# A change to a kernel

A Trainium2 kernel in raw Bass. Each change is traced through the code before it is run; then its result is given, and at the end why.

## The inputs

From the reference program:

~~~python
D_MODEL = 1024
BATCH = 1
SEQ = 256
DEPTH = 2
CHUNK = 64
Q_BLOCK = 128
CONV_DIM = D_MODEL // 2
CONV_WIDTH = 3
HG_HEADS = 4
HG_DK = 128
HG_DV = (D_MODEL // 2) // HG_HEADS
HG_FDIM = HG_HEADS * HG_DK
HG_WIDTH = HG_HEADS * HG_DV
SB_HEADS = 16
SB_HEAD_DIM = D_MODEL // SB_HEADS
SB_WIDTH = SB_HEADS * SB_HEAD_DIM
D_FF = 4 * D_MODEL
N_EVEN = (DEPTH + 1) // 2
N_ODD = DEPTH // 2
AB_IN = 3 * CONV_DIM + 2 * HG_FDIM + 2 * HG_WIDTH
AB_MIX = CONV_DIM + HG_WIDTH
AB_SPLITS = [CONV_DIM, 2 * CONV_DIM, 3 * CONV_DIM,
             3 * CONV_DIM + HG_FDIM, 3 * CONV_DIM + 2 * HG_FDIM,
             3 * CONV_DIM + 2 * HG_FDIM + HG_WIDTH]
EPS = 1e-6
SSM_GROUP = 16
N_GROUPS = D_MODEL // SSM_GROUP
SSM_STATE = 64
N_HEADS = 16
HEAD_DIM = D_MODEL // N_HEADS
ATTN_DIM = N_HEADS * HEAD_DIM
D_FF_2 = 4 * D_MODEL
N_A_LAYERS = DEPTH // 2
N_B_LAYERS = DEPTH - N_A_LAYERS
RMS_EPS = 1e-6
DT_MIN = 1e-3
DT_MAX = 1e-1
_drawn_inputs = setup_inputs
def setup_inputs(seed=0):
    out = dict(first_inputs(seed))
    for name, value in second_inputs(seed + 1).items():
        if name != "x":
            out[name + "_2"] = value
    return out
def setup_inputs(seed=0):
    import zlib
    import numpy as np
    out = dict(_drawn_inputs(seed))
    spreads = {}
    factors = {'norm_mix': 4.422,
     'norm_mlp': 20.273,
     'hg_norm': 64.0,
     'lb_logits': 6.332,
     'q_norm': 200.0,
     'k_norm': 200.0,
     'mix_norm_2': 60.011,
     'ssm_log_dt_2': 27.096,
     'ssm_a_re_2': 64.0,
     'ssm_a_im_2': 24.896,
     'ssm_b_re_2': 36.504,
     'ssm_b_im_2': 34.632,
     'ssm_c_re_2': 35.336,
     'ssm_c_im_2': 35.848,
     'kv_norm_2': 57.532,
     'mlp_norm_2': 31.239,
     'w_qkv': 5.119,
     'w_out_c': 5.06,
     'b_f_2': 7.678}
    for name, (base, spread) in spreads.items():
        noise = np.random.default_rng([zlib.crc32(name.encode()), seed]).standard_normal(out[name].shape)
        drawn = base * np.exp(spread * noise) if base else spread * noise
        out[name] = __import__('jax').numpy.asarray(drawn.astype(out[name].dtype))
    for name, factor in factors.items():
        out[name] = (out[name] * factor).astype(out[name].dtype)
    return out
~~~

## The kernel

This version passes the check below. Parts that the changes do not touch are left out, as marked.

~~~python
from contextlib import ExitStack
import numpy as np
import concourse.bass as bass
from concourse import mybir
F32 = mybir.dt.float32
F32R = mybir.dt.float32r
I32 = mybir.dt.int32
ALU = mybir.AluOpType
ACT = mybir.ActivationFunctionType
AX = mybir.AxisListType
P = 128
D = 1024
# ... lines 13 to 65 left out
def write(nc, p, out, table):
    ctx = ExitStack()
    with ctx:
# ... lines 69 to 139 left out
        act_mlp = signal("scalar_mlp_step")
        act_mix = signal("scalar_mixer_step")
        w_used = signal("w_used")
        ada_read = signal("ada_stage_read")
        ada_col = signal("ada_columns")
        ada_sum = signal("ada_half_summed")
        pe_norm = signal("tensor_norm_sum")
        h_free = signal("split_tile_used")
        pe_mix = signal("tensor_mixer_step")
        sgn, nsgn = small[:, 40:41], small[:, 41:42]
        u0, vt0 = carve(24 * S, NB * 512)
        u0 = u0.rearrange("p (m t) -> p m t", m=24)
        vt0 = vt0.rearrange("p (b n) -> p b n", b=NB)
        u1, vt1, work1 = carve(16 * S, NB * D, ARENA - 16 * S - NB * D)
        qk1 = u1.rearrange("p (m t) -> p m t", m=16)
        vt1 = vt1.rearrange("p (b n) -> p b n", b=NB)
        xn = arena[:, 20480:20480 + KT * S].rearrange("p (k t) -> p k t", k=KT)
        u2, vt2, fox_f, work2 = carve(16 * S, NB * D, 1024, ARENA - 16 * S - NB * D - 1024)
        qk2 = u2.rearrange("p (m t) -> p m t", m=16)
        vt2 = vt2.rearrange("p (b n) -> p b n", b=NB)
        squares0 = arena[:, 0:KT * S].rearrange("p (k t) -> p k t", k=KT)
        masks = [arena[:, ARENA - 1024 + n * P:ARENA - 1024 + (n + 1) * P] for n in range(8)]
        adaf = ada[:].rearrange("p s n -> p (s n)")
        squares_ssm = adaf[:, 2048:4096].rearrange("p (k t) -> p k t", k=KT)
        def pool_constants():
            pool.memset(ident[:], 0.0)
            pool.memset(blk[:], 0.0)
            pool.memset(eps16[:], EPS / 16)
            pool.memset(jt[:], 0.0)
            pool.memset(ones[:], 1.0 / D)
            pool.memset(ones_h[:], 1.0 / P)
            pool.memset(eps[:], EPS)
            pool.memset(one[:], 1.0)
            pool.memset(halfpi[:], float(np.pi / 2)).then_inc(*pool_step.mark())
            pool.wait_ge(*pool_step.last())
            pool.affine_select(out=ident[:], in_=ident[:], compare_op=ALU.not_equal, fill=1.0, base=0,
                               pattern=[[-1, P]], channel_multiplier=1)
            pool.affine_select(out=jt[:], in_=jt[:], compare_op=ALU.not_equal, fill=-1.0, base=-64,
                               pattern=[[-1, P]], channel_multiplier=1).then_inc(*pool_step.mark())
            pool.wait_ge(*pool_step.last())
            pool.affine_select(out=jt[:], in_=jt[:], compare_op=ALU.not_equal, fill=1.0, base=64,
                               pattern=[[-1, P]], channel_multiplier=1).then_inc(*pool_step.mark())
            pool.wait_ge(*pool_step.last())
            pool.memset(blk[0:64, 0:64], 1.0 / HD).then_inc(*pool_step.mark())
            pool.wait_ge(*pool_step.last())
            pool.memset(blk[64:128, 64:128], 1.0 / HD).then_inc(*consts.mark())
            pool.wait_ge(*consts.last())
        def pool_masks():
            pool.memset(arena[:, ARENA - 1024:ARENA], 0.0).then_inc(*pool_step.mark())
            for lev in range(7):
                c = 2 ** lev
                view = masks[lev].rearrange("p (n a c) -> p n a c", a=2, c=c)
                pool.wait_ge(*pool_step.last())
                pool.memset(view[:, :, 1, :], 1.0).then_inc(*pool_step.mark())
            for lev in range(7):
                c = 2 ** lev
                n = P // (2 * c)
                view = masks[lev].rearrange("p (n r) -> p n r", n=n)
                pool.wait_ge(*pool_step.last())
                pool.affine_select(out=view, in_=view, compare_op=ALU.is_ge, fill=0.0, base=0,
                                   pattern=[[-2 * c, n], [0, 2 * c]],
                                   channel_multiplier=1).then_inc(*pool_step.mark())
                pool.wait_ge(*pool_step.last())
                pool.affine_select(out=view, in_=view, compare_op=ALU.is_ge, fill=0.0, base=c - 1,
                                   pattern=[[2 * c, n], [0, 2 * c]],
                                   channel_multiplier=-1).then_inc(*pool_step.mark())
            pool.wait_ge(*consts.last())
            pool.tensor_copy(masks[7], ident[:]).then_inc(*pool_step.mark("masks"))
        xa_flat = xa[:].rearrange("p k t -> p (k t)")
        def ada_slot(g, kh):
            if g < START_GROUPS:
# ... lines 211 to 217 stand in the diff
            return t, ada_here[n % 3], n // 3 + 1
        def ada_load(queue, n):
            g, kh = START_GROUPS + n // 2, n % 2
            t, here, _ = ada_slot(g, kh)
            src = p["ada"][4 * g:4 * g + 4, :, kh * 512:(kh + 1) * 512].rearrange("a p n -> p a n")
            queue.dma_start(t.rearrange("p (a n) -> p a n", a=4), src).then_inc(here, 16)
        def pe_group(g, row_bank=7):
            if g >= START_GROUPS + 1:
                pe.wait_ge(*ada_row.at(g - 1))
            for kh in range(2):
                t, here, n = ada_slot(g, kh)
                t = t.rearrange("p (a k n) -> p a k n", a=4, k=4)
                pe.wait_ge(here, 16 * n)
                for k in range(4):
                    for a in range(4):
                        m = pe.matmul(PS[32 * a:32 * a + 32, row_bank * 512:row_bank * 512 + P],
                                      cpad[:, 4 * kh + k, :], t[:, a, k, :], start=kh == 0 and k == 0,
                                      stop=kh == 1 and k == 3, skip_group_check=True, tile_position=(0, 32 * a))
                m.then_inc(*ada_read.mark(2 * (g - START_GROUPS) + kh))
        def act_rows(g, row_bank=7):
            act.wait_ge(*ada_read.at(2 * (g - START_GROUPS) + 1))
            if g >= 4:
                act.wait_ge(*ada_col.at(g - 4))
            act.activation(ada_rows[:, g % 4, :], bank(row_bank, P), ACT.Copy).then_inc(*ada_row.mark(g))
            for n in (2 * (g - START_GROUPS) + 3, 2 * (g - START_GROUPS) + 4):
                if g >= START_GROUPS and n < 40:
                    ada_load(act, n)
        def pe_columns(g, at=ADA_COLS):
            pe.wait_ge(*ada_row.at(g))
            pe.matmul(PS[:, at + 4 * g:at + 4 * g + 4], ada_rows[:, g % 4, :], ident[:, 0:97:32],
                      start=True, stop=True, skip_group_check=True).then_inc(*ada_col.mark(g))
        def ada_total(g):
            return ada_rows[:].rearrange("p a n -> p (a n)") if g % 2 else arena[:, 22528:23040]
        def vec_ada_add(g, k):
            kh = k // 4
            t, here, n = ada_slot(g, kh)
            rows = t.rearrange("p (a k n) -> p a k n", a=4, k=4)[:, :, k % 4, :]
            total = ada_total(g).rearrange("p (a n) -> p a n", a=4)
            c_k = cpad[:, k, 0:1]
            if k % 4 == 0:
                vec.wait_ge(here, 16 * n)
            if k == 0:
                vec.wait_ge(*ada_col.at(max(g - 2, 9)))
                m = vec.tensor_scalar(total, rows, c_k, None, ALU.mult)
            else:
                vec.wait_ge(*ada_sum.last())
                m = vec.scalar_tensor_tensor(total, rows, c_k, total, ALU.mult, ALU.add)
            m.then_inc(*(ada_sum.mark(2 * (g - START_GROUPS) + kh) if k % 4 == 3 else ada_sum.mark()))
        def vec_ada(c, part):
            for n in sums_at(c, part):
                vec_ada_add(10 + n // 8, n % 8)
        def pe_total_columns(g, at=ADA_COLS):
            pe.wait_ge(*ada_sum.at(2 * (g - START_GROUPS) + 1))
            for a in range(4):
                m = pe.matmul(PS[:, at + 4 * g + a:at + 4 * g + a + 1], ada_total(g)[:, a * P:(a + 1) * P],
# ... lines 273 to 287 stand in the diff
            vec.tensor_tensor(mod[:, a0:a1], PS[:, at + a0:at + a1], par["ada_b"][:, a0:a1],
                              ALU.add).then_inc(*vec_mod.mark(a1))
            vec.wait_ge(*vec_mod.last())
        def vec_gain(j, g, scale_cols):
            vec.scalar_tensor_tensor(gain[:], scale_cols, 1.0, g, ALU.add, ALU.mult).then_inc(
                *vec_norm.mark(j, "gain"))
            vec.wait_ge(*vec_norm.last())
        def act_prep(q):
            s = q % 2
            act.wait_ge(w_here[s], 16 * (q // 2 + 1))
            if q >= 2:
                act.wait_ge(*w_used.at(q - 2))
            for h in range(2):
                c = slice(h * 1024, (h + 1) * 1024)
                act.activation(whi[s][:, c], stage[s][:, c], ACT.Copy).then_inc(*w_hi.mark(q, h))
        def vec_prep(q):
            s = q % 2
            for h in range(2):
                c = slice(h * 1024, (h + 1) * 1024)
                vec.wait_ge(*w_hi.at(q, h))
                vec.tensor_tensor(wlo[s][:, c], stage[s][:, c], whi[s][:, c].bitcast(F32),
                                  ALU.subtract).then_inc(*w_lo.mark(q, h))
        def pe_up(q, o_of, token_major=False, wide=False, first=None, apart=False, norm=None, free=False):
            s = q % 2
            wh = whi[s][:].rearrange("p (k n) -> p k n", k=KT)
            wl = wlo[s][:].rearrange("p (k n) -> p k n", k=KT)
            h_hi, h_lo = (hh_wide, hl_wide) if wide else (hh, hl)
            def product(t, w, a, k, start, stop):
                c = slice(t * P, (t + 1) * P)
                if token_major:
                    return pe.matmul(o_of(t), a[:, k, c], w[:, k, :], start=start, stop=stop,
                                     skip_group_check=True)
                return pe.matmul(o_of(t), w[:, k, c], a[:, k, :], start=start, stop=stop, skip_group_check=True)
            if first is not None:
                hi_of, lo_of = first
                for k in range(KT):
                    if k % 4 == 0:
                        pe.wait_ge(*w_lo.at(q, k // 4))
                    pe.wait_ge(*hi_of(k))
                    for t in range(2):
                        product(t, wh, h_hi, k, k == 0 and (t == 0 or apart), False)
                        product(t, wl, h_hi, k, False, False)
                if norm is not None:
                    pe_strips(norm)
                for k in range(KT):
                    pe.wait_ge(*lo_of(k))
                    for t in range(2):
                        m = product(t, wh, h_lo, k, False, k == KT - 1)
                m.then_inc(*w_used.mark(q))
                if norm is not None:
                    pe_sum(norm)
                return
            for t in range(2):
                for k in range(KT):
                    if t == 0 and k % 4 == 0:
                        pe.wait_ge(*w_hi.at(q, k // 4))
                    product(t, wh, h_hi, k, k == 0, False)
                    product(t, wh, h_lo, k, False, False)
                for k in range(KT):
                    if t == 0 and k % 4 == 0:
                        pe.wait_ge(*w_lo.at(q, k // 4))
                    m = product(t, wl, h_hi, k, False, k == KT - 1)
                    if t == 1 and free and k < KT - 1:
                        m.then_inc(*h_free.mark(q, k))
            m.then_inc(*w_used.mark(q))
        def half_bank(q, b=0):
            return lambda t: PS[:, (b + q % 2) * 512 + t * S:(b + q % 2) * 512 + (t + 1) * S]
        def pe_gemm(q0, n, evacuated, token_major=False, first=None, norm=None, after=None, free=False,
                    banks=None):
            for i in range(n):
                q = q0 + i
# ... lines 359 to 362 left out
                if after is not None and i in after:
                    after[i]()
        def act_copies(q0, n, dst, token_major=False, scale=None, before_last=None):
            for i in range(n):
                q = q0 + i
                act_prep(q + 1)
                if i == n - 1 and before_last is not None:
                    before_last()
                act.wait_ge(*w_used.at(q))
                if scale is not None:
# ... lines 373 to 379 left out
        def vec_scaled(q0, n, dst, scale=None, before=None, after=None, b=0):
            for i in range(n):
                q = q0 + i
                vec_prep(q + 1)
                if before is not None and i in before:
# ... lines 385 to 387 left out
                if scale is None:
# ... lines 389 to 392 left out
                if after is not None and i in after:
                    after[i]()
        def vec_residual(q0, j, gate, g):
            for i in range(4):
# ... lines 397 to 401 left out
                for t in range(2):
                    tile = 2 * i + t
                    c = gate[:, tile:tile + 1] if gate is not None else one[:]
# ... lines 405 to 409 left out
        def act_residual(q0, j, g, n=4, between=None):
            per = KT // n
            for i in range(n):
                act_prep(q0 + i + 1)
                if between is not None and i in between:
                    between[i]()
# ... lines 416 to 435 left out
        def act_tile_hi(j, k, g, behind=None):
            act.wait_ge(*vec_norm.at(j, "x", k))
            if behind is not None:
# ... lines 439 to 471 left out
        def act_part(j):
            b = SUM_BANK[j] * 512
            act.wait_ge(*pe_norm.at(j, "strips"))
            act.activation(rstd[:], PS[:, b:b + S], ACT.Copy).then_inc(*act_norm.mark(j, "part"))
        def pe_sum(j):
            b = SUM_BANK[j] * 512 + S
            pe.wait_ge(*act_norm.at(j, "part"))
# ... lines 479 to 512 left out
        def pe_mlp(l, j, between=None):
# ... lines 514 to 518 left out
                    pe.wait_ge(*vec_mlp.at(l, c - 2, "evacuated"))
                width = S + 2 if l < 2 else S
                def out_of(t):
                    b, o = up_bank(l, c, t)
                    return PS[:, b * 512 + o:b * 512 + o + width]
                pe_up(q, out_of, wide=l < 2, first=None if c else split_of(j), apart=l < 2,
                      norm=None if c else j)
            def down(q, c):
                s = q % 2
                wh = whi[s][:].rearrange("p (k n) -> p k n", k=2)
                wl = wlo[s][:].rearrange("p (k n) -> p k n", k=2)
                if c == MLP_CHUNKS - 1:
                    pe.wait_ge(*vec_mlp.at(l, c, "lo"))
                    pe.wait_ge(*w_lo.at(q, 1))
                    for n in range(KT):
                        for kk in range(2):
                            for w, a in ((wh, ah), (wh, al), (wl, ah)):
                                m = pe.matmul(PS[:, n * S:(n + 1) * S], w[:, kk, n * P:(n + 1) * P],
                                              a[:, kk * S:(kk + 1) * S], start=False,
                                              stop=kk == 1 and w is wl, skip_group_check=True)
                        if n == KT - 1:
                            m.then_inc(*w_used.mark(q))
                        elif n % 2:
                            m.then_inc(*pe_norm.mark("end", l, n))
                    return
                for i, (w, a) in enumerate(((wh, ah), (wh, al), (wl, ah))):
                    pe.wait_ge(*(act_mlp.at(l, c, "hi"), vec_mlp.at(l, c, "lo"), w_lo.at(q, 0))[i])
                    for kk in range(2):
                        if i == 0:
                            pe.wait_ge(*w_hi.at(q, kk))
                        elif i == 2 and kk:
                            pe.wait_ge(*w_lo.at(q, 1))
                        for n in range(KT):
                            m = pe.matmul(PS[:, n * S:(n + 1) * S], w[:, kk, n * P:(n + 1) * P],
                                          a[:, kk * S:(kk + 1) * S],
                                          start=c == 0 and kk == 0 and n % 2 == 0 and i == 0, stop=False,
                                          skip_group_check=True)
                m.then_inc(*w_used.mark(q))
            if l < 2:
                pe.wait_ge(*vec_norm.at(j, "shift lo"))
            up(q0, 0)
            for c in range(MLP_CHUNKS):
                if c + 1 < MLP_CHUNKS:
                    up(q0 + 2 * c + 1, c + 1)
                down(q0 + 2 * c + 2 if c + 1 < MLP_CHUNKS else q0 + 2 * c + 1, c)
                if between is not None:
                    between(c)
        def act_mlp_program(l, j, between=None, early=False):
            q0 = MLP_AT[l]
            def square(c):
                act.wait_ge(*vec_mlp.at(l, c, "evacuated"))
                if l < 2:
                    for t in range(2):
                        a = act_a[:, t * S:(t + 1) * S]
                        m = act.activation(a, a, ACT.Relu, bias=shift_out(c)[:, t:t + 1])
                    m.then_inc(*act_mlp.mark(l, c, "relu"))
                    act.wait_ge(*act_mlp.last())
                act.activation(act_a[:], act_a[:], ACT.Square).then_inc(*act_mlp.mark(l, c, "squared"))
            def split(c, q_before):
                act.wait_ge(*w_used.at(q_before))
                act.wait_ge(*act_mlp.at(l, c, "squared"))
                act.activation(ah[:], act_a[:], ACT.Copy).then_inc(*act_mlp.mark(l, c, "hi"))
            act_prep(q0 + 1)
            act_part(j)
            act_root(j)
            square(0)
            for c in range(MLP_CHUNKS - 1):
                q = q0 + 2 * c + 1
                split(c, q - 1)
                act_prep(q + 1)
                if early:
                    act_prep(q + 2)
                    square(c + 1)
                else:
                    square(c + 1)
                    act_prep(q + 2)
                if between is not None:
                    between(c)
            q = q0 + 2 * MLP_CHUNKS - 1
            split(MLP_CHUNKS - 1, q - 1)
            if q + 1 < TOTAL:
                act_prep(q + 1)
        def vec_mlp_program(l, j, between=None):
            q0 = MLP_AT[l]
            a2 = act_a[:].rearrange("p (a t) -> p a t", a=2)
            def evacuate(q, c):
                vec.wait_ge(*w_used.at(q))
                if c:
                    vec.wait_ge(*vec_mlp.at(l, c - 1, "lo"))
                if l < 2:
                    b = up_bank(l, c, 0)[0] * 512 + S
                    vec.tensor_copy(shift_out(c), PS[:, b:b + 513:512])
                    m = vec.tensor_tensor(a2, up_view(l, c), rstd2, ALU.mult)
                else:
                    m = vec.scalar_tensor_tensor(a2, up_view(l, c), 0.0, rstd2, ALU.max, ALU.mult)
                m.then_inc(*vec_mlp.mark(l, c, "evacuated"))
            def split(c):
                vec.wait_ge(*act_mlp.at(l, c, "hi"))
                vec.tensor_tensor(al[:], act_a[:], ah[:].bitcast(F32), ALU.subtract).then_inc(
                    *vec_mlp.mark(l, c, "lo"))
            vec_prep(q0 + 1)
            vec_rstd(j)
            evacuate(q0, 0)
            for c in range(MLP_CHUNKS - 1):
                q = q0 + 2 * c + 1
                split(c)
                vec_prep(q + 1)
                if between is not None:
                    between(c, 0)
                evacuate(q, c + 1)
                vec_prep(q + 2)
                if between is not None:
                    between(c, 1)
            q = q0 + 2 * MLP_CHUNKS - 1
            split(MLP_CHUNKS - 1)
            if q + 1 < TOTAL:
                vec_prep(q + 1)
        def vec_mlp_end(l, j, gate, g=None):
            for n in range(KT + 2):
                if n < KT - 2 and n % 2 == 0:
                    vec.wait_ge(*pe_norm.at("end", l, n + 1))
                if n == KT - 2:
                    vec.wait_ge(*w_used.at(MLP_AT[l] + 2 * MLP_CHUNKS - 1))
                if n < KT:
                    vec.scalar_tensor_tensor(x[:, n, :], PS[:, n * S:(n + 1) * S],
                                             gate[:, n:n + 1] if gate is not None else one[:],
                                             x[:, n, :], ALU.mult, ALU.add).then_inc(*vec_norm.mark(j, "x", n))
                if n >= 2 and g is not None:
                    vec_tile_lo(j, n - 2, g)
        def act_mlp_end(j, g):
            for k in range(KT):
                act_tile_hi(j, k, g)
                act_tile_square(j, k)
        HG0 = 24 * S + NB * 512
        pre, suf, ql, kl, kk_, sc0, sc1, y_, t1, ql2, kl2, p_, cv, t0 = [
            arena[:, HG0 + n * 1024:HG0 + (n + 1) * 1024] for n in range(14)]
        a_b, a_c, a_h, hq, hf, hg = (u0[:, 4 * n:4 * n + 4, :] for n in range(6))
        def heads(t):
            return t.rearrange("p (h t) -> p h t", h=HG_HEADS)
        sc0h = sc0.rearrange("p (h t) -> p h t", h=HG_HEADS)
        sc1h = sc1[:, 0:512].rearrange("p (h t) -> p h t", h=HG_HEADS)
        hqf = u0[:, 12:16, :].rearrange("p h t -> p (h t)")
        hg_ex = small[:, 28:40]
        hg_keys = [(ql, kl), (ql2, kl2)]
        def score_bank(lev):
            return 4 if lev < 0 else 2 + 2 * (lev % 2)
        def pool_hgrn():
            for h in range(2):
# ... lines 667 to 791 left out
        def vec_mixer0():
# ... lines 793 to 818 left out
                settle()
                if lev >= 2:
                    vec.wait_ge(*pe_mix.at("hgrn scores", lev - 2))
                vec.tensor_tensor(seg(q_)[:, :, 1, :], seg(hqf)[:, :, 1, :], seg(pre)[:, :, 1, :],
                                  ALU.mult).then_inc(*vec_mix.mark())
                vec.tensor_tensor(seg(k_)[:, :, 0, :], seg(kk_)[:, :, 0, :], seg(suf)[:, :, 0, :],
                                  ALU.mult).then_inc(*vec_mix.mark("hgrn scaled", lev))
                if lev < 7:
                    settle()
                    vec.tensor_tensor(seg(suf)[:, :, 0, :], seg(suf)[:, :, 0, :], right_total,
                                      ALU.mult).then_inc(*vec_mix.mark())
                    settle()
                    vec.tensor_tensor(seg(pre)[:, :, 1, :], seg(pre)[:, :, 1, :], left_total,
                                      ALU.mult).then_inc(*vec_mix.mark())
            def conv_product():
                vec.wait_ge(*act_out.at(9))
                vec.tensor_tensor(heads(p_), a_c, a_h, ALU.mult).then_inc(*vec_mix.mark("conv product"))
            def conv_sum():
                for sh, tap, d in ((1, 1, t1), (2, 0, t0)):
                    vec.wait_ge(*act_mix.at("conv tap", tap))
                    settle()
                    vec.tensor_tensor(heads(cv)[:, :, sh:S], heads(cv)[:, :, sh:S], heads(d)[:, :, 0:S - sh],
                                      ALU.add).then_inc(*vec_mix.mark())
                settle()
                vec.tensor_tensor(heads(cv), heads(cv), a_b, ALU.mult).then_inc(*vec_mix.mark("conv"))
            def gated(i):
                two = slice(2 * i - 24, 2 * i - 22)
                vec.wait_ge(*act_out.at(i))
                vec.tensor_tensor(heads(y_)[:, two, :], heads(y_)[:, two, :], hg[:, two, :], ALU.mult).then_inc(
                    *vec_mix.mark("hgrn gated", i))
            for i in range(14):
                vec_prep(i + 1)
                if i == 2:
                    forget()
                if i == 3:
                    vec.wait_ge(*pool_step.at("masks"))
                    vec.wait_ge(*pool_step.at("hgrn cleared"))
                if i == 4:
                    vec.wait_ge(*act_out.at(3))
                if 4 <= i <= 11:
                    level(i - 4)
                    keep_scores(i - 5)
                if i == 10:
                    conv_product()
                if i == 12:
                    settle()
                    keep_scores(6)
                    vec.wait_ge(*pe_mix.at("hgrn far"))
                    settle()
                    vec.tensor_copy(sc0h[:, :, P:S], bank(6).rearrange("p (h t) -> p h t", h=HG_HEADS)).then_inc(
                        *vec_mix.mark("hgrn scores"))
                    conv_sum()
            gated(12)
            gated(13)
            for m in range(4):
                vec.wait_ge(*act_mix.at("hgrn hi", m))
                vec.tensor_tensor(hl[:, m, :], heads(cv)[:, m, :], hh[:, m, :].bitcast(F32),
                                  ALU.subtract).then_inc(*vec_mix.mark("hgrn lo", m))
            vec.wait_ge(*vec_mix.at("hgrn gated", 13))
            for h in range(HG_HEADS):
                vec.wait_ge(*act_mix.at("hgrn squares", h | 1))
                vec.scalar_tensor_tensor(heads(y_)[:, h, :], PS[:, 2048 + h * S:2048 + (h + 1) * S],
                                         par["hg_norm"][:, h:h + 1], heads(y_)[:, h, :],
                                         ALU.mult, ALU.mult).then_inc(*vec_mix.mark("hgrn weighted", h))
            vec.wait_ge(*act_mix.at("hgrn root"))
            vec.reciprocal(kl[:, 0:S], kl[:, 0:S]).then_inc(*vec_mix.mark("hgrn rstd"))
            for h in range(HG_HEADS):
                vec.wait_ge(*pe_mix.at("hgrn spread", h))
                vec.tensor_tensor(heads(y_)[:, h, :], heads(y_)[:, h, :], hgrn_spread(h), ALU.mult).then_inc(
                    *vec_mix.mark("hgrn y", 4 + h))
            for m in range(4, 8):
# ... lines 890 to 898 stand in the diff
            if i >= 8:
                return bank(4 + i % 2).rearrange("p (a n) -> p a n", a=2)
            return PS[:, 2048 + i % 2 * 1024:2048 + (i % 2 + 1) * 1024].rearrange("p (a n) -> p a n", a=2)[:, :, 0:S]
        STRIPS_AT = {2: 0, 4: 1, 6: 2, 8: 3}
        ROOT_AT = {3: 0, 5: 1, 7: 2, 9: 3}
        RSTD_AT = {4: 0, 8: 1, 9: 2, 10: 3}
        SPREAD_AT = {5: 0, 9: 1, 10: 2, 11: 3}
        NORMED_AT = {6: 0, 10: 1, 11: 2}
        def pair_of(n):
            return qk1[:, 2 * n:2 * n + 2, :].rearrange("p m t -> p (m t)")
        def head_sums(n):
            return PS[:, 1024 + n * S:1024 + (n + 1) * S]
        def pe_head_strips(n):
            if n:
                pe.wait_ge(*act_mix.at("stick root", n - 1))
            for a in range(4):
                pe.wait_ge(*act_mix.at("stick squares", 2 * n + a // 2))
                m = pe.matmul(head_sums(n)[32 * a:32 * a + 32, :], blk[:, 0:P:4],
                              head_sq[n % 2][:, a * S:(a + 1) * S], start=True, stop=True, skip_group_check=True,
                              tile_position=(0, 32 * a))
            m.then_inc(*pe_mix.mark("stick sums", n))
        def pe_head_spread(n):
            pe.wait_ge(*vec_mix.at("stick rstd", n))
            if n:
                pe.wait_ge(*vec_mix.at("stick qk normed", n - 1))
            for a in (0, 2, 1, 3):
                if a == 1:
                    pe.wait_ge(*pe_mix.at("stick spread", n, 0))
                m = pe.matmul(PS[:, a * S:(a + 1) * S], half_heads[32 * a:32 * a + 32, :],
                              head_rs[n][32 * a:32 * a + 32, :], start=True, stop=True, skip_group_check=True,
                              tile_position=(32 * a, 0))
                if a >= 2:
                    m.then_inc(*pe_mix.mark("stick spread", n, a - 2))
        def pe_qkv():
            pe.wait_ge(*vec_norm.at(2, "shift lo"))
            for i in range(12):
                q = Q_QK + i
                if i >= 2:
                    pe.wait_ge(*act_out.at(q - 2))
                if i < 8:
                    pe_up(q, lambda t: PS[:, qkv_bank(i, t):qkv_bank(i, t) + S + 2], wide=True,
                          first=None if i else split_of(2), apart=True, norm=None if i else 2, free=i == 7)
                else:
                    pe_up(q, half_bank(q, 4), True,
                          first=(lambda k: act_norm.at(2, "hi in full", k),
                                 lambda k: vec_norm.at(2, "lo in full", k)) if i == 8 else None)
                if i in STRIPS_AT:
                    pe_head_strips(STRIPS_AT[i])
                if i in SPREAD_AT:
                    pe_head_spread(SPREAD_AT[i])
                if i - 1 in QKV_GROUPS:
                    pe_columns(QKV_GROUPS[i - 1])
                if i in QKV_GROUPS:
                    pe_group(QKV_GROUPS[i])
        def act_qkv(shift):
            for i in range(12):
                q = Q_QK + i
                act_prep(q + 1)
                if i == 0:
                    act_part(2)
                    act_root(2)
                if i == 1:
                    act.wait_ge(*w_used.at(Q_QK - 1))
                    act.wait_ge(*pool_step.at("stick mask"))
                    act.activation(ah[:, 0:P], ident[:], ACT.Copy)
                    act.activation(ah[:, P:S], mask_f, ACT.Copy).then_inc(*act_mix.mark("stick mask"))
                if i in ROOT_AT:
                    n = ROOT_AT[i]
                    act.wait_ge(*pe_mix.at("stick sums", n))
                    act.activation(head_rs[n], head_sums(n), ACT.Sqrt, bias=eps[:]).then_inc(
                        *act_mix.mark("stick root", n))
                if i == 7:
# ... lines 971 to 990 left out
                if i in QKV_GROUPS:
                    act_rows(QKV_GROUPS[i])
# ... lines 993 to 1143 left out
        def vec_stick(side):
            def settle():
                vec.wait_ge(*vec_mix.last())
            vec.memset(late, 0.0).then_inc(*vec_mix.mark())
            vec_heads_normed(3)
            settle()
            vec.memset(late[:, P - 1:P], 1.0)
            for n in (0, 1):
                vec.memset(prs[n][:, W:W + 1], 1.0).then_inc(*vec_mix.mark())
            settle()
            for step in range(KT + 2):
                if step < KT:
                    for h in (2 * step, 2 * step + 1):
                        vec.wait_ge(*act_mix.at("stick om", h))
                        if step:
                            vec.wait_ge(*vec_mix.at("stick weights", h - 2))
                        vec.tensor_tensor_scan(prs[h % 2][:, 0:W][:, ::-1], om[h % 4][:, ::-1], late[:, ::-1], 1.0,
                                               ALU.mult, ALU.max).then_inc(*vec_mix.mark("stick later", h))
                    for h in (2 * step, 2 * step + 1):
                        vec.wait_ge(*vec_mix.at("stick later", h))
                        vec.tensor_tensor(bt[h % 4], bt[h % 4], prs[h % 2][:, 1:W + 1], ALU.mult).then_inc(
                            *vec_mix.mark("stick weights", h))
                if step in side:
                    side[step]()
                if step >= 2:
                    vec_pair_lo("stick", step - 2)
# ... lines 1170 to 1201 left out
        def vec_ssm_angles():
# ... lines 1203 to 1218 left out
            for part in (PI_A, PI_B, PI_C):
                vec.wait_ge(*vec_mix.last())
                vec.scalar_tensor_tensor(th, rn, -part, th, ALU.mult, ALU.add).then_inc(*vec_mix.mark())
# ... lines 1222 to 1262 left out
        def vec_table(n):
# ... lines 1264 to 1271 left out
            i, part = (n - 8) % 24 // 3, (n - 8) % 3
# ... lines 1273 to 1288 left out
            elif n < 32 and part == 0:
                times(prod, jb_bar, powi[7 - i])
            elif n < 32 and part == 1:
# ... lines 1292 to 1296 left out
            elif part == 0:
                vec.tensor_tensor(gic(to_out)[:, :, i, :], gc(cs), wide(powr[i + 1]), ALU.mult).then_inc(
                    *vec_mix.mark("table", n))
            elif part == 1:
# ... lines 1301 to 1843 left out
        def scalar_program():
# ... lines 1845 to 1847 left out
            act.activation(small[:, 8:16], par["c"], ACT.Sigmoid).then_inc(*act_mix.mark("c"))
            act.wait_ge(par2_here, 16)
            act.wait_ge(x_here, 16)
            act.wait_ge(*consts.at())
            act_first_norm()
            act.wait_ge(*vec_mix.at("hgrn logits"))
            act.activation(hg_ex, hg_ex, ACT.Exp).then_inc(*act_mix.mark("hgrn exp"))
            for g in range(START_GROUPS):
                act_rows(g, 2 + g)
                if g % 2 == 0 and g:
                    act_prep(0)
            act_first_modulated()
            act_mixer0()
            act.wait_ge(*vec_norm.at(1, "gain"))
            act_shift_hi(1, SHIFTS[1])
            act_residual(Q_OUT0, 1, NORMS[1])
            act_mlp_program(0, 1, between=act_ada_loads)
            act.wait_ge(*vec_norm.at(2, "gain"))
            act_shift_hi(2, SHIFTS[2])
            act_mlp_end(2, NORMS[2])
            act_qkv(SHIFTS[2])
            act_stick({c: (lambda g=g: act_rows(g, 4)) for c, g in STICK_GROUPS.items()})
            act.wait_ge(*vec_norm.at(3, "gain"))
            act_shift_hi(3, SHIFTS[3])
            act_residual(Q_OUT1, 3, NORMS[3], between={0: act_ssm_load_weights})
            act_mlp_program(1, 3, between=act_ssm_taps, early=True)
            act.wait_ge(*pool_step.at("toeplitz"))
            act_full(4)
            act_ssm()
            act_glu()
            act_mlp_program(2, 5)
            act_mlp_end(6, NORMS[6])
            act_gate_weights()
            act_prep(Q_K2 + 1)
            act_part(6)
            act_root(6)
            act_prep(Q_K2 + 2)
            act_gates()
            act_prep(Q_K2 + 3)
            act_gates_rest()
            act_prep(Q_K2 + 4)
            act_copies(Q_V2, 4, vt2, scale=rcol, before_last=lambda: act_tiles_again(9, Q_Q2 - 1))
            act_fox_mask()
            preps(act_prep, Q_Q2, 4)
            act_fox()
            act_residual(Q_OUT2, 7, NORMS[7])
            act_mlp_program(3, 7)
            act_full(8)
            for k in range(0, KT, 2):
                act.wait_ge(*vec_norm.at(8, "normed", k + 1))
                act.dma_start(out[:, k:k + 2, :], xa[:, k:k + 2, :]).then_inc(out_here, 16)
            act.wait_ge(out_here, 64)
        def vector_program():
            vec.memset(hh_wide[:, :, S:S + 2].bitcast(F32), 0.0)
            vec.memset(hl_wide[:, :, S:S + 2].bitcast(F32), 0.0)
            vec.memset(cpad[:], 0.0).then_inc(*vec_mod.mark())
            vec.wait_ge(par_here, 16)
            vec.wait_ge(*act_mix.at("c"))
            vec.wait_ge(*vec_mod.last())
            vec.tensor_tensor(cpad[:, :, 0], small[:, 8:16], par["c"], ALU.mult).then_inc(*vec_mod.mark("c"))
            vec.wait_ge(x_here, 16)
            vec_first_norm()
            vec.wait_ge(par2_here, 16)
            vec_hgrn_bounds()
            vec_prep(0)
            vec_mod_add(0, 16)
            vec_gain(0, par["norm_mix"][:, 0:KT], mod[:, 8:16])
            vec_first_modulated()
            vec_mixer0()
            vec_mod_add(16, 40)
            vec_gain(1, par["norm_mlp"][:, 0:KT], mod[:, 32:40])
# ... lines 1919 to 1930 stand in the diff
            vec_mlp_program(1, 3, between=vec_ssm_tables)
            vec.wait_ge(*pool_step.at("toeplitz"))
            vec_mlp_end(1, 4, gate2b)
            vec_full(4, NORMS[4])
            vec_ssm()
            vec_glu(5, NORMS[5])
            vec_mlp_program(2, 5)
            vec_mlp_end(2, 6, None, NORMS[6])
            vec_scaled(Q_K2, 4, qk2[:, 8:16, :], before={0: lambda: vec_rstd(6)},
                       after={1: vec_gates_normed, 2: vec_gates}, b=4)
            preps(vec_prep, Q_V2, 4)
            for k in range(KT):
                vec_tile_lo(9, k, NORMS[9])
            vec_scaled(Q_Q2, 4, qk2[:, 0:8, :], HD ** -0.5)
            vec_fox()
            vec_residual(Q_OUT2, 7, None, NORMS[7])
            vec_mlp_program(3, 7)
            vec_mlp_end(3, 8, None)
            vec_full(8, NORMS[8])
        def tensor_program():
            pe.wait_ge(*consts.at())
            pe_first_norm()
            pe.wait_ge(*vec_mod.at("c"))
            for g in range(START_GROUPS):
                pe_group(g, 2 + g)
                if g:
                    pe_columns(g - 1)
            pe_columns(START_GROUPS - 1)
            pe_mixer0()
            pe_gemm(Q_OUT0, 4, added(1, Q_OUT0),
                    first=(lambda k: act_mix.at("hgrn hi", k), lambda k: vec_mix.at("hgrn lo", k)), free=True)
            pe_mlp(0, 1, between=pe_totals)
            pe_qkv()
            pe_stick({c: (lambda g=g: pe_group(g, 4)) for c, g in STICK_GROUPS.items()}
                     | {c + 1: (lambda g=g: pe_columns(g, 5 * 512)) for c, g in STICK_GROUPS.items()})
            pe_gemm(Q_OUT1, 4, added(3, Q_OUT1), first=mixed_of("stick"), free=True)
            pe_mlp(1, 3, between=pe_ssm_taps)
            pe_full(4)
            pe_ssm()
            pe_gemm(Q_GLU, 8, vec_out.at, free=True, banks=lambda q: half_bank(q, 6),
                    first=(lambda k: act_mix.at("ssm hi", k), lambda k: vec_mix.at("ssm lo", k)))
            pe_mlp(2, 5)
            pe_gemm(Q_K2, 4, vec_out.at, first=split_of(6), norm=6, after={1: pe_gates},
                    banks=lambda q: half_bank(q, 4))
            pe_gemm(Q_V2, 4, act_out.at, token_major=True, free=True)
            pe_gemm(Q_Q2, 4, vec_out.at, first=split_of(9))
            pe_fox()
            pe_gemm(Q_OUT2, 4, added(7, Q_OUT2), first=mixed_of("fox"), free=True)
            pe_mlp(3, 7)
            pe_full(8)
        sync_program()
        gpsimd_program()
        scalar_program()
        vector_program()
        tensor_program()
def tiles(w):
    k, n = w.shape
    return w.reshape(k // P, P, n // CW, CW).transpose(2, 1, 0, 3).reshape(n // CW, P, -1)
def row_tiles(w):
    return w.reshape(-1, 2, P, D).transpose(0, 2, 1, 3).reshape(-1, P, 2 * D)
def mlp_tiles(w1, w2):
    a, b = tiles(w1), row_tiles(w2)
    mixed = np.stack([a[1:], b[:-1]], axis=1).reshape(-1, P, 2 * D)
    return [a[:1], mixed, b[-1:]]
def cols(v):
    v = np.asarray(v)
    return v.reshape(-1, P).T
def layout(i):
    g = {k: np.asarray(v) for k, v in i.items()}
    w_in = g["w_in_ab"][0]
    c5 = D // 2
    order = [w_in[:, n * c5:(n + 1) * c5] for n in (0, 1, 2, 3, 4, 6, 5)]
# ... lines 2003 to 2045 left out
~~~

## The check

Each version is built for the chip and then run in the instruction-level simulator with its race detector on. The run must end, and the outputs must be finite and agree with the reference within bounds. A version can fail by a data race, a semaphore race, a deadlock, NaN or inf, wrong values, a read of memory that it has not written, or a refusal by the build. The simulator fills memory that was never written with NaN and refuses most reads of bytes that still belong to an earlier tile.

## Change 1, to the kernel above

~~~diff
--- before.py
+++ after.py
@@ -211,7 +211,7 @@
                 n = 2 * g + kh
                 return arena[:, 2048 * (n + 1):2048 * (n + 2)], ada_here[3 + n], 1
             n = 2 * (g - START_GROUPS) + kh
-            if g >= 18:
+            if g >= 22:
                 o = 10240 + n % 3 * 2048
                 return arena[:, o:o + 2048], ada_here[n % 3], n // 3 + 1
             t = xa_flat if n % 3 == 2 else adaf[:, (n % 3) * 2048:(n % 3 + 1) * 2048]
@@ -273,15 +273,15 @@
                               one[:], start=True, stop=True, skip_group_check=True)
             m.then_inc(*ada_col.mark(g))
         def sums_at(c, part):
-            return [n for n in range(64) if n * 28 // 64 == 2 * c + part]
+            return [n for n in range(96) if n * 28 // 96 == 2 * c + part]
         def act_ada_loads(c):
-            for half in range(16):
-                if (4 * half + 3) * 28 // 64 // 2 == c - 1:
+            for half in range(24):
+                if (4 * half + 3) * 28 // 96 // 2 == c - 1:
                     act.wait_ge(*ada_sum.at(12 + half))
                     ada_load(act, 15 + half)
         def pe_totals(c):
             for g in MLP0_GROUPS:
-                if (8 * (g - 10) + 7) * 28 // 64 // 2 == c - 1:
+                if (8 * (g - 10) + 7) * 28 // 96 // 2 == c - 1:
                     pe_total_columns(g)
         def vec_mod_add(a0, a1, at=ADA_COLS):
             vec.wait_ge(*ada_col.at(a1 // 4 - 1))
@@ -890,9 +890,9 @@
                 vec.wait_ge(*act_mix.at("hgrn hi", m))
                 vec.tensor_tensor(hl[:, m, :], heads(y_)[:, m - 4, :], hh[:, m, :].bitcast(F32),
                                   ALU.subtract).then_inc(*vec_mix.mark("hgrn lo", m))
-        MLP0_GROUPS = range(10, 18)
-        QKV_GROUPS = {9: 18, 10: 19}
-        STICK_GROUPS = {0: 20, 2: 21, 4: 22, 6: 23}
+        MLP0_GROUPS = range(10, 22)
+        QKV_GROUPS = {}
+        STICK_GROUPS = {2: 22, 5: 23}
         def qkv_bank(i, t):
             return (4 + 2 * (i % 2) + t) * 512
         def qkv_view(i):
@@ -1919,12 +1919,12 @@
             vec_shift_lo(1, SHIFTS[1])
             vec_residual(Q_OUT0, 1, gate1, NORMS[1])
             vec_mlp_program(0, 1, between=vec_ada)
-            vec_mod_add(40, 72)
+            vec_mod_add(40, 88)
             vec_gain(2, par["norm_mix"][:, KT:2 * KT], mod[:, UNITS + 8:UNITS + 16])
             vec_shift_lo(2, SHIFTS[2])
             vec_mlp_end(0, 2, gate2, NORMS[2])
             vec_qkv(NORMS[2], SHIFTS[2])
-            vec_stick({0: lambda: vec_mod_add(72, 80), 8: lambda: vec_mod_add(80, 96, 5 * 512)})
+            vec_stick({8: lambda: vec_mod_add(88, 96, 5 * 512)})
             vec_gain(3, par["norm_mlp"][:, KT:2 * KT], mod[:, UNITS + 32:UNITS + 40])
             vec_shift_lo(3, SHIFTS[3])
             vec_residual(Q_OUT1, 3, gate1b, NORMS[3])
~~~

### Trace

1. The hunks in order.
- `ada_slot`: the arena slots at `10240 + n % 3 * 2048` begin at group 22 instead of 18. Groups 18 to 21 now use `adaf[:, 0:2048]`, `adaf[:, 2048:4096]` and `xa_flat`.
- `sums_at`, `act_ada_loads`, `pe_totals`: 96 sums instead of 64, 24 halves instead of 16. They touch `ada_sum`, `ada_here[0..2]`, `ada_col` and PSUM columns from `ADA_COLS`.
- Group tables: groups 10 to 21 in the first MLP, none in QKV, 22 and 23 at stick steps 2 and 5. They touch `ada_row`, `ada_read`, `ada_rows`, banks 4 and 5.
- `vector_program`: `vec_mod_add(40, 88)`, and one `vec_mod_add(88, 96, 5 * 512)` at step 8.

2. Constants. `act_ada_loads` waits on `ada_sum.at(12 + half)`, and group 10, `kh` 0 marks `2 * (10 - START_GROUPS)`. That gives START_GROUPS = 4. The last load is n = 2·(23−4)+1 = 39, which agrees with `n < 40`. Weight tiles are [128, 2048], and w1 has 8 × 4096 values per partition, so MLP_CHUNKS = 16. Vector's `between` runs for c = 0 to 14.

3. Are all sums issued? The largest index is 95·28//96 = 27, so c = 13, part 1. Every n of 0 to 95 falls in one (c, part) with c ≤ 13. Groups run from 10 to 10 + 95//8 = 21, and marks from 12 to 35.

4. Are all loads issued once? Half 0: 3·28//96//2 = 0, so c = 1, load 15. Half 11: 47·28//96 = 13, //2 = 6, c = 7, load 26. Half 23: 95·28//96//2 = 13, c = 14, load 38, inside ScalarE's c = 0 to 14. `act_rows(22)` has n = 39 and 40 and issues 39 only. `act_rows(23)` has 41 and 42 and issues none. Each `ada_here` count `16 * (n // 3 + 1)` keeps its numbering. Load n+3 follows `ada_sum.at(n)`, which follows the vector wait for load n, so each semaphore has one DMA in flight.

5. Can the denser schedule deadlock in the MLP? Load h+15 is needed by sum n = 4h+12, and ScalarE issues it at the end of trip c_h+1, where c_h is the trip of sum 4h+3. The gap of 9 sums is 9·28/96 = 2.625 parts, against 3.94 before. With idx(n) = 7n//24:
- h=0: idx(3)=0, c_h=0; idx(12)=3, trip 1 part 1.
- h=1: idx(7)=2, c_h=1; idx(16)=4, trip 2 part 0.
- h=8: idx(35)=10, c_h=5; idx(44)=12, trip 6 part 0.
- h=20: idx(83)=24, c_h=12; idx(92)=26, trip 13 part 0.

So there are trips where VectorE needs, in `between(c, 0)`, a load that ScalarE issues in its own `between(c)`.

6. Trip c = 2 is followed on both engines. VectorE runs `split(2)`, `vec_prep(q + 1)`, then `between(2, 0)`. This holds n = 14 to 17 (idx 4: 7·14//24 = 4, 7·17//24 = 4). Sum n = 16 is group 12, k = 0, slot number 2·8 = 16, and it waits `vec.wait_ge(here, 16 * n)` with `ada_here[1]` at 16·6 = 96, which needs load 16. Load 16 is half 1, issued when (7·28//96)//2 = 1 = c − 1, that is in ScalarE's `between(2)`.

7. What stands before ScalarE's `between(2)`? The call `act_mlp_program(0, 1, between=act_ada_loads)` leaves `early=False`, so the order is `split(2)`, `act_prep(q + 1)`, `square(3)`, `act_prep(q + 2)`, `between(2)`. `square(3)` starts with `act.wait_ge(*vec_mlp.at(l, c, "evacuated"))` for c = 3. VectorE marks that in `evacuate(q, c + 1)`, which it issues after `between(c, 0)`. The ScalarE sequencer cannot pass its `wait_ge` to reach the `dma_start`, and VectorE cannot pass its wait on `ada_here[1]` to reach the evacuation. The cycle is:
- VectorE waits for load 16;
- load 16 sits behind `square(3)`;
- `square(3)` waits for `evacuate(q, 3)`;
- that evacuation sits behind the VectorE wait.

8. Could another increment bring `ada_here[1]` to 96? Its loads are n = 1, 4, 7, 10, 13, 16: the sixth is load 16. `act_rows(g)` issues 2(g−4)+3 and +4, so group 9 issues 13 and 14, and no `act_rows` runs for groups 10 to 21. The semaphore stands at 80 and stays there.

9. The same count on the original shows why it differed. There idx(n) = 7n//16. For h=1, idx(7) = 3 gives c_h = 1 and the load at the end of trip 2, while idx(16) = 7 is trip 3 part 1. For h=0, idx(3) = 1 puts the load at the end of trip 1, and idx(12) = 5 is trip 2. The load always came a trip ahead of its use. The new spacing removes that margin.

10. Does anything fail before trip 2 part 0? For h=0, load 15 into slot 0 is needed in `between(1, 1)`, after `evacuate(q, 2)` and `vec_prep(q + 2)`. ScalarE's `square(2)` can then pass. `act_prep(q + 2)` waits on `w_used.at(q)`, already met for the evacuation. `ada_sum.at(12)` was marked at n = 3 in trip 0. Load 15 goes out and this case closes. Its write to slot 0 is ordered after the reads of half 12 by that same wait.

11. Sum n = 8 (group 11, idx 2, trip 1 part 0) needs load 14 from `act_rows(9)` and `ada_col.at(9)`; both come earlier. Sum n = 16 also waits `ada_col.at(10)`. `pe_totals` issues group 10 when idx(7)//2 = 1 = c − 1, after `down(…, 2)`. That `down` needs `w_lo.at(q + 1)` and "lo" of chunk 2, which VectorE issued before `between(2, 0)`, so this wait alone would be met. It comes second in `vec_ada_add` and is never reached.

12. The later places, briefly. `pe_totals` for group 21 falls at c = 14, inside PE's range. `pe_group(22)` begins with `pe.wait_ge(*ada_row.at(g - 1))`, that is mark 21, and `act_rows` no longer runs for group 21. The original had the same form for group 18 with mark 17. The definition of `signal` is left out, so this is not decided here. Loads 36 to 38 now write arena 10240 to 16384 during the first MLP and must survive until stick step 2, while `qk1`, `vt1` and `work1` are in use; the lines that carve `work1` further are left out. Both places lie after the first MLP in execution.

13. Weighing. The cycle of steps 6 to 8 rests only on printed lines and on program order within the VectorE and ScalarE streams, so it holds on every schedule. It is met in trip 2 of the first MLP. The possible overwrite of the arena slots and the unmarked `ada_row.at(21)` come later or depend on unseen lines. The forecast is that the run stops in a deadlock, with VectorE waiting on `ada_here[1]` ≥ 96 and ScalarE waiting on the "evacuated" mark of chunk 3.

Verdict before the run: it deadlocks (chance of passing: 2 in 100).

### Result

The version deadlocked.

~~~text
DeadlockException: Deadlock detected!
simulate(): machine quiescent with 10 timeline(s) still parked — deadlock:
  Core 0: DVE waits for ACT, ACT waits for DVE.
  Core 0: DVE is stuck at I-3249 (EventSemaphore, just before kernel.py:261): ada_here1 (Sem103) is 80 and must be >= 96. ACT I-972 (DMACopy, kernel.py:223) would add 16, but comes 6 instructions after I-963, where ACT is stuck; 7 more instructions would add to it.
  Core 0: ACT is stuck at I-963 (Activation, kernel.py:573): vector_mlp_step (Sem126) is 6 and must be >= 7. DVE I-3256 (TensorTensor, kernel.py:611) would add 1, but comes 5 instructions after I-3249, where DVE is stuck; 121 more instructions would add to it.
  Core 0: PL is stuck at I-512 (Memset, kernel.py:1077): vector_norm_step (Sem124) is 43 and must be >= 46. DVE I-3613 (TensorScalarPtr, kernel.py:292) would add 1, but comes 205 instructions after I-3249, where DVE is stuck; 146 more instructions would add to it.
  Core 0: SP is stuck at I-115 (DMACopy, kernel.py:1819): w_lo_ready (Sem122) is 50 and must be >= 52. DVE I-3258 (TensorTensor, kernel.py:308) would add 1, but comes 6 instructions after I-3249, where DVE is stuck;
~~~

## Trying a fix

Steps 6 to 8 found it. VectorE holds at `ada_here1` 80 against 96, load 16; ScalarE holds at `vector_mlp_step` 6 against 7, the "evacuated" mark of chunk 3. `act_ada_loads` must issue each load one trip earlier: its `c - 1` is too late for 96 sums.

~~~diff
--- before.py
+++ after.py
@@ -277,5 +277,5 @@
         def act_ada_loads(c):
             for half in range(24):
-                if (4 * half + 3) * 28 // 96 // 2 == c - 1:
+                if (4 * half + 3) * 28 // 96 // 2 == c:
                     act.wait_ge(*ada_sum.at(12 + half))
                     ada_load(act, 15 + half)
~~~

Load 15 + h now goes out at the end of the trip of sum 4h+3; sum 4h+12 lies two or three parts later, always in a later trip. ScalarE now waits for sums of its own trip, but their `w_hi`, loads and `ada_col` marks are all issued before or apart from that wait. Loads end at trip 13. The risk is in left-out lines: stick steps 5 and 6, PSUM columns to 88, and uses of `xa` or `adaf`. Chance of passing: 77 in 100.

The patched version passed the check.

The run confirms that the loads now reach VectorE in time, and that nothing behind the old stop fails the check; a chip was not tried. The patch cures the fault and keeps the denser schedule. The words "must issue each load one trip earlier" were too strict: by step 10, load 15 came in time as it stood; the patch moves them all by one rule. It gives up some run-ahead: at the end of a trip ScalarE may now wait for VectorE's sums of that same trip. The doubts over left-out lines in the forecast did not come true in the check.

## Why change 1 failed

The rule comes from the code: each engine's stream runs in program order, so a load placed behind `square(c + 1)` cannot serve VectorE's `between(c, 0)`, which precedes `evacuate(q, c + 1)`. With divisor 64, sum 4h+12 fell four parts after sum 4h+3, so its trip came after the one that issued its load.

A chip would likely hang too (not run): the Trainium skill's "Debugging Trainium Hangs" names unsatisfiable semaphore waits as a usual cause.

The trace in hindsight. Steps 6 to 8 decided it. One detail of step 12 is false: loads 36 to 38 "must survive until stick step 2". Load 38 belongs to group 23, which is read at stick step 5. Its close, "Both places lie after the first MLP in execution", also does not hold for the writes of these loads, which the same step puts in the first MLP; they still come after trip 2, so the forecast stands. Step 4's "Load n+3 follows `ada_sum.at(n)`" holds only for loads 15 to 38; load 39 is issued in `act_rows(22)`, behind `ada_read.at(37)`.

Step 2 inferred START_GROUPS and MLP_CHUNKS without their definitions; the message's "121 more" fits 4·32 − 7, which bears on MLP_CHUNKS alone; for START_GROUPS, the wait for 96 does: with `vector_mlp_step` at 6, VectorE is in `between(2, 0)`, where only sum 16 (group 12) waits for a load, and 96 on `ada_here1` means slot number 16 = 2·(12 − 4). Step 8 relied on left-out lines for the early loads; the value 80 confirms it.

The patched version touches neither doubt of step 12, `ada_row.at(21)` and the arena slots, and it passes, so neither fails the check.

To carry over. When work interleaved between two engines' loops is packed more densely, compute for each load the trip and position of its issue and of its first use. Then check that no wait ahead of the issue depends on an instruction that the consumer issues after that use.
